# A change to a kernel

A Trainium2 kernel in Tile for eight cores. Each change is traced through the code before it is run; then its result is given, and at the end why.

## The inputs

From the reference program:

~~~python
D_MODEL = 1024
BATCH = 1
SEQ = 512
DEPTH = 1
SSM_D_INNER = 1024
SSM_HEAD_DIM = 64
SSM_HEADS = SSM_D_INNER // SSM_HEAD_DIM
SSM_GROUPS = 2
SSM_STATE = 128
SSM_CONV = 4
SSM_CHUNK = 128
SSM_XBC = SSM_D_INNER + 2 * SSM_GROUPS * SSM_STATE
SSM_NORM_EPS = 1e-5
NSA_HEADS = 16
NSA_KV_HEADS = 4
NSA_HEAD_DIM = 64
NSA_Q = NSA_HEADS * NSA_HEAD_DIM
NSA_KV = NSA_KV_HEADS * NSA_HEAD_DIM
CMP_BLOCK = 32
CMP_STRIDE = 16
CMP_HIDDEN = NSA_HEAD_DIM
SLC_BLOCK = 64
SLC_TOP_N = 16
N_LOCAL_BLOCKS = 2
FORCED_SCORE = 1e4
WINDOW = 512
SLC_Q_BLOCK = 16
WIN_Q_BLOCK = 128
ROPE_THETA = 10000.0
D_MIX = SSM_D_INNER + NSA_Q
IN_SPLITS = (SSM_D_INNER, SSM_XBC, SSM_HEADS, NSA_Q, 6 * NSA_KV, 3 * NSA_HEADS)
D_IN_PROJ = 5184
D_FF = 2816
FFN_CONV = 3
NORM_EPS = 1e-6
kernel_name = "hymba_ssd_nsa_convffn_layer"
~~~

The reference program's inputs, by name, type and shape, before any split over the cores:

~~~text
x: bfloat16 [1, 512, 1024]
norm1_g: bfloat16 [1, 1024]
w_in: bfloat16 [1, 1024, 5184]
ssm_conv_w: bfloat16 [1, 4, 1536]
ssm_conv_b: bfloat16 [1, 1536]
ssm_dt_bias: bfloat16 [1, 16]
ssm_a_log: bfloat16 [1, 16]
ssm_d: bfloat16 [1, 16]
ssm_norm_g: bfloat16 [1, 1024]
cmp_k_pos: bfloat16 [1, 32, 64]
cmp_k_w1: bfloat16 [1, 2048, 64]
cmp_k_b1: bfloat16 [1, 64]
cmp_k_w2: bfloat16 [1, 64, 64]
cmp_v_pos: bfloat16 [1, 32, 64]
cmp_v_w1: bfloat16 [1, 2048, 64]
cmp_v_b1: bfloat16 [1, 64]
cmp_v_w2: bfloat16 [1, 64, 64]
attn_norm_g: bfloat16 [1, 1024]
w_out: bfloat16 [1, 2048, 1024]
norm2_g: bfloat16 [1, 1024]
ffn_w_up: bfloat16 [1, 1024, 5632]
ffn_conv_w: bfloat16 [1, 3, 5632]
ffn_conv_b: bfloat16 [1, 5632]
ffn_w_down: bfloat16 [1, 2816, 1024]
final_norm_g: bfloat16 [1024]
~~~

## The kernel

This version passes the check below. Parts that the changes do not touch are left out, as marked.

~~~python
import numpy as np
import ml_dtypes
import concourse.bass as bass
from concourse import mybir
F = mybir.dt.float32
B = mybir.dt.bfloat16
ALU = mybir.AluOpType
ACTF = mybir.ActivationFunctionType
AX = mybir.AxisListType
ds = bass.ds
NEG = -1e30
def input_shard_spec():
    return {}
def _consts():
    bf = ml_dtypes.bfloat16
    i = np.arange(128)
    ident = np.eye(128)
    R = np.zeros((128, 128))
# ... lines 19 to 28 left out
    triu = (i[:, None] <= i[None, :]).astype(np.float64)
    maskT = np.where(i[:, None] <= i[None, :], 0.0, NEG)
    maskN = np.where(i[:, None] >= i[None, :], 0.0, NEG)
# ... lines 32 to 38 left out
    big = np.concatenate([triu, maskT, maskN, mcN, mcT, valid[:, :8]], axis=1).astype(bf)
    rope = np.concatenate([R, sel_s, R @ sel_s, sel_w, R @ sel_w], axis=1).astype(bf)
    inv = 1.0 / (10000.0 ** (np.arange(0, 64, 2) / 64.0))
    ang = t[None, :] * inv[:, None]
    cs = np.concatenate([np.tile(np.cos(ang), (4, 1)), np.tile(np.sin(ang), (4, 1))], axis=1).astype(bf)
    return ident.astype(bf), big, cs, rope
def kernel(tc, ins, outs):
    nc = tc.nc
    out = outs[0]
    PE, ACT, DVE, POOL, SP = nc.tensor, nc.scalar, nc.vector, nc.gpsimd, nc.sync
# ... lines 49 to 56 left out
    with tc.sbuf_pool(name="sb", bufs=1) as sb, tc.psum_pool(name="psp", bufs=1) as pp, \
            tc.sbuf_pool(name="wk", bufs=2) as wk, \
            tc.manual_schedule():
        def ps1(name="ps1", dt=F, shape=None):
            return pp.tile(shape or [128, 512], dt, tag="ps1", bufs=4, name=name)
        def ps2(name="ps2", dt=F, shape=None):
            return pp.tile(shape or [128, 1024], dt, tag="ps2", bufs=2, name=name)
        def rsqrt(o, i_, n, eps):
            p_ = o.shape[0]
            ACT.activation(o, i_, ACTF.Sqrt, scale=1.0 / n, bias=epst[0:p_, (0 if eps == 1e-6 else 1):(1 if eps == 1e-6 else 2)])
            DVE.reciprocal(o, o)
# ... lines 68 to 79 left out
        cs_ = sb.tile([128, 512], B, name="cs_")
        DVE.memset(cs_[64:128, :], 0.0)
        hs = sb.tile([128, 128], B, name="hs")
        DVE.memset(hs[:], 0.0)
        mpad = sb.tile([128, 3, 128], B, name="mpad")
        DVE.memset(mpad[:], 0.0)
        vca = sb.tile([128, 65], B, name="vca")
        DVE.memset(vca[:], 1.0)
        xpads = []
        for j in range(4):
            xp = sb.tile([128, 516], B, name=f"xpad{j}")
            DVE.memset(xp[:, 0:3], 0.0)
            xpads.append(xp)
        ident = sb.tile([128, 128], B, name="ident")
        prA = sb.tile([8, 128], B, name="prA")
        ACT.dma_start(out=prA[:], in_=ins["norm1_g"][0].rearrange("(a b) -> a b", b=128))
        preload(ACTF.Sqrt)
# ... lines 97 to 99 left out
        for i in range(4):
            if i == 1:
                SP.dma_start(out=ident[:], in_=ident_d[:, :])
# ... lines 103 to 108 left out
        w2 = sb.tile([128, 192], B, name="w2")
        DVE.memset(w2[:], 0.0)
# ... lines 111 to 113 left out
        fb = ins["ffn_conv_b"][0].unsqueeze(0)
# ... lines 115 to 118 left out
        cb = ins["ssm_conv_b"][0].unsqueeze(0)
        for j, off in enumerate((pid * 128, gid * 128 + 1024, gid * 128 + 1280)):
            POOL.dma_start(out=prow[4 * j:4 * j + 4, :], in_=cw[:, ds(off, 128)])
            POOL.dma_start(out=prow[12 + j:13 + j, :], in_=cb[:, ds(off, 128)])
        POOL.dma_start(out=prow[15:16, 0:64], in_=ins["cmp_k_b1"][0].unsqueeze(0))
        POOL.dma_start(out=prow[15:16, 64:128], in_=ins["cmp_v_b1"][0].unsqueeze(0))
# ... lines 125 to 128 left out
        cs = sb.tile([128, 1024], B, name="cs", tag="CSY")
# ... lines 130 to 136 left out
        SP.dma_start(out=w2[0:64, 0:64], in_=ins["cmp_k_w2"][0])
        wload(wN, 0, kvh * 64 + 3600 + 768, 64)
        SP.dma_start(out=w2[0:64, 64:128], in_=ins["cmp_k_w2"][0])
        wload(wN, 64, kvh * 64 + 3600 + 1280, 64)
        smallbc = sb.tile([128, 6], B, name="smallbc")
        for j, nm in enumerate(("ssm_dt_bias", "ssm_a_log", "ssm_d")):
            POOL.dma_start(out=smallbc[:, 2 * j:2 * j + 2],
                           in_=ins[nm][0].unsqueeze(0)[:, ds(pid * 2, 2)].to_broadcast([128, 2]))
# ... lines 145 to 148 left out
        SP.dma_start(out=w2[64:128, 128:192], in_=ins["cmp_v_w2"][0])
# ... lines 150 to 153 left out
        Rm, selsI, selsR, selwI, selwR = [ropec[:, k * 128:(k + 1) * 128] for k in range(5)]
        triu, maskT, maskN, mcN = [big[:, k * 128:(k + 1) * 128] for k in range(4)]
# ... lines 156 to 158 left out
        pt = ps2("pt", B, [128, 1024])
        PE.transpose(pt[:, 0:8], prA[:, :], ident[0:8, 0:8])
# ... lines 161 to 164 left out
        phs = [[ps1(f"php{a}{b}", B, [128, 4, 256]) for b in range(2)] for a in range(2)]
        def n1_tr(i):
            for k in range(8):
                PE.transpose(phs[i // 2][k // 4][:, k % 4, (i % 2) * 128:(i % 2) * 128 + 128], xt[i][:, k * 128:(k + 1) * 128], ident[:])
        def n1_ev(a):
            sl = slice(a * 256, (a + 1) * 256)
            for k in range(8):
                b = k // 4
                if k < 5:
                    DVE.tensor_scalar(out=hT[0][:, k, sl], in0=phs[a][b][:, k % 4, :], scalar1=pcA[:, k:k + 1], scalar2=None, op0=ALU.mult)
                else:
                    ACT.activation(hT[1][:, k - 5, sl], phs[a][b][:, k % 4, :], ACTF.Copy, scale=pcA[:, k:k + 1])
        ACT.activation(xn4[:, 0, :], xt[0], ACTF.Square, accum_out=ss[:, 0:1])
        DVE.tensor_tensor_reduce(out=xn4[:, 1, :], in0=xt[1], in1=xt[1], scale=1.0, scalar=0.0,
                                 op0=ALU.mult, op1=ALU.add, accum_out=ss[:, 1:2])
# ... lines 180 to 185 left out
        DVE.tensor_tensor_reduce(out=xn4[:, 2, :], in0=xt[2], in1=xt[2], scale=1.0, scalar=0.0,
                                 op0=ALU.mult, op1=ALU.add, accum_out=ss[:, 2:3])
        ACT.activation(xn4[:, 3, :], xt[3], ACTF.Square, accum_out=ss[:, 3:4])
        ACT.activation(rs[:], ss[:], ACTF.Sqrt, scale=1.0 / 1024, bias=epst[:, 0:1])
        DVE.reciprocal(rs[:], rs[:])
# ... lines 191 to 193 left out
        DVE.tensor_tensor(rsl[:], rs[:], rsh[:], ALU.subtract)
        w1 = sb.tile([128, 32, 128], B, name="w1", tag="w1")
        POOL.memset(w1[0:64, :, 64:128], 0.0)
        POOL.memset(w1[64:128, :, 0:64], 0.0)
        xo = sb.tile([128, 1024], B, name="xo")
        POOL.memset(xo[64:128, :], 0.0)
        vaug = sb.tile([128, 4, 2, 65], B, name="vaug")
        POOL.memset(vaug[:], 1.0)
        trf = sb.tile([128, 256], F, name="trf")
        POOL.memset(trf[:, 128:256], 1.0)
# ... lines 204 to 213 left out
        wo = sb.tile([128, 16, 1024], B, name="wo")
        wov = ins["w_out"][0].rearrange("(k p) c -> p k c", p=128)
        for j in range(4):
            SP.dma_start(out=wo[:, 4 * j:4 * j + 4, :], in_=wov[:, 4 * j:4 * j + 4, :])
# ... lines 218 to 220 left out
        for j in range(2):
            SP.dma_start(out=wu[:, :, j, :], in_=wuv[:, :, ds(pid * 352 + j * 2816, 352)])
        wd = [sb.tile([128, 8, 1024], B, name=f"wd{i}", tag=("WD0", "WD1", "WT")[i]) for i in range(3)]
        wdv = ins["ffn_w_down"][0].rearrange("(r q) c -> q r c", q=352)
        for i in range(3):
            w = min(128, 352 - 128 * i)
            SP.dma_start(out=wd[i][0:w, :, :], in_=wdv[128 * i:128 * i + w, :, :])
        def projT(c0, name, p=None):
            p = ps1(name) if p is None else p
            for k in range(8):
                PE.matmul(p[:], lhsT=wT[:, k, c0:c0 + 128], rhs=hT[k // 5][:, k % 5, :], start=(k == 0), stop=(k == 7))
            return p
        cosT = sb.tile([128, 512], F, name="cosT", tag="TMT")
        sinT = sb.tile([128, 512], F, name="sinT", tag="TCE")
        def rope_in(p, nm):
            xc = sb.tile([128, 512], B, name=f"xc_{nm}", tag=f"xc_{nm}")
            xs_ = sb.tile([128, 512], B, name=f"xs_{nm}", tag=f"xs_{nm}")
            DVE.tensor_tensor(xc[:], p[:], cosT[:], ALU.mult)
            DVE.tensor_tensor(xs_[:], p[:], sinT[:], ALU.mult)
            return xc, xs_
        def rope_mm(xc, xs_, I, R, dst):
            p = ps1("rp")
            PE.matmul(p[:], lhsT=I, rhs=xc[:], start=True, stop=False)
            PE.matmul(p[:], lhsT=R, rhs=xs_[:], start=False, stop=True)
            ACT.copy(dst, p[:])
        qT = sb.tile([128, 512], B, name="qT", tag="qT")
        kd = [sb.tile([128, 512], B, name=f"kd{j}", tag=f"kd{j}") for j in range(2)]
        kvc = sb.tile([128, 512], B, name="kvc", tag="kvc")
        xbc = [sb.tile([128, 512], B, name=f"xbc{j}", tag=f"xbc{j}") for j in range(3)]
        pc = sb.tile([128, 32], F, name="pc")
        cacc = sb.tile([128, 4, 512], F, name="cacc", tag="A8")
        cac2 = sb.tile([128, 4, 512], F, name="cac2", tag="B8")
        def conv_a(j):
            a_, c_ = cacc[:, j, :], cac2[:, j, :]
            xp = xpads[j]
            ACT.activation(a_, xp[:, 3:515], ACTF.Identity, scale=pc[:, 4 * j + 3:4 * j + 4], bias=pc[:, 12 + j:13 + j])
            ACT.activation(c_, xp[:, 1:513], ACTF.Copy, scale=pc[:, 4 * j + 1:4 * j + 2])
        def conv_d(j):
            a_, c_ = cacc[:, j, :], cac2[:, j, :]
            xp = xpads[j]
            DVE.scalar_tensor_tensor(out=a_, in0=xp[:, 2:514], scalar=pc[:, 4 * j + 2:4 * j + 3], in1=a_, op0=ALU.mult, op1=ALU.add)
            DVE.scalar_tensor_tensor(out=c_, in0=xp[:, 0:512], scalar=pc[:, 4 * j:4 * j + 1], in1=c_, op0=ALU.mult, op1=ALU.add)
            POOL.tensor_tensor(a_, a_, c_, ALU.add)
        def conv_s(j):
            ACT.activation(xbc[j][:], cacc[:, j, :], ACTF.Silu)
# ... lines 266 to 277 stand in the diff
        p = projT(0, "p_xs")
        prs = ps1("prs")
        for i in range(4):
            PE.matmul(prs[:, i * 128:(i + 1) * 128], lhsT=rsh[:, i:i + 1].to_broadcast([128, 128]), rhs=ident[:], start=True, stop=False)
            PE.matmul(prs[:, i * 128:(i + 1) * 128], lhsT=rsl[:, i:i + 1].to_broadcast([128, 128]), rhs=ident[:], start=False, stop=True)
        rsT = sb.tile([128, 512], F, name="rsT", tag="TEA")
        ACT.copy(rsT[:], prs[:])
        preload(ACTF.Silu)
        DVE.tensor_tensor(xpads[0][:, 3:515], p[:], rsT[:], ALU.mult)
        pt = ps1("pt1", B, [128, 1024])
        PE.transpose(pt[:, 0:32], prow[:, :], ident[0:32, 0:32])
        DVE.tensor_copy(pc[:], pt[:, 0:32])
        p = projT(128, "p_B")
        conv_a(0)
        DVE.tensor_tensor(xpads[1][:, 3:515], p[:], rsT[:], ALU.mult)
        conv_d(0)
        p = projT(256, "p_C")
        conv_a(1)
        DVE.tensor_tensor(xpads[2][:, 3:515], p[:], rsT[:], ALU.mult)
        conv_d(1)
        conv_s(0)
        p = projT(384, "p_z")
        sz = sb.tile([128, 512], B, name="sz", tag="sz")
        conv_a(2)
        DVE.tensor_tensor(cosT[:], cs[:, 0:512], rsT[:], ALU.mult)
        DVE.tensor_tensor(sinT[:], cs[:, 512:1024], rsT[:], ALU.mult)
        pq_ = projT(512, "p_q", ps2("p_q")[:, 0:512])
        DVE.tensor_tensor(sz[:], p[:], rsT[:], ALU.mult)
        conv_s(1)
        conv_d(2)
# ... lines 308 to 327 stand in the diff
        DVE.tensor_copy(dtb[:], smallbc[:])
# ... lines 329 to 342 stand in the diff
        PE.transpose(pt2[:, 0:32], prow2[:, :], ident[0:32, 0:32])
        for i in range(3):
            w = min(128, 352 - 128 * i)
            PE.transpose(pt2[0:w, 32 + 8 * i:40 + 8 * i], pf[:, 128 * i:128 * i + w], ident[0:8, 0:8])
        DVE.tensor_copy(pc2[:], pt2[:, 0:32])
        pcf = sb.tile([128, 24], F, name="pcf")
        DVE.tensor_copy(pcf[:, 0:16], pt2[:, 32:48])
# ... lines 350 to 412 stand in the diff
        for j in range(32):
            PE.matmul(ph[:, 32:63], lhsT=w1[:, j, :], rhs=kvc[:, j:j + 481:16], start=(j == 0), stop=(j == 31))
        hb = sb.tile([128, 1], F, name="hb")
        DVE.tensor_tensor(hb[:], ph[:, 0:1], pc[:, 15:16], ALU.add)
        hu = sb.tile([128, 31], F, name="hu")
# ... lines 418 to 488 stand in the diff
            for i in range(4):
                PE.matmul(pz[:, h, i * 32:(i + 1) * 32], lhsT=qT[hp, i * 128:(i + 1) * 128], rhs=kcT[hp, 0:32], start=(i == 0), stop=False, skip_group_check=True)
        for h in range(2):
# ... lines 492 to 518 stand in the diff
                           shared_outs=[yr[0][:], yr[1][:], h2a[0][:], h2a[1][:], r2a[:], ur[0][:], ur[1][:], ur[2][:], fin[0][:], fin[1][:]]) as cc:
            def xchg(k, o, i_, **kw):
# ... lines 521 to 527 stand in the diff
            DVE.reciprocal(gv, gv)
            vld = sb.tile([128, 1], F, name="vld")
            DVE.tensor_copy(vld[:], valid)
            for h in range(2):
                DVE.tensor_scalar(out=gate[:, 0, h, 0:1], in0=gate[:, 0, h, 0:1], scalar1=vld[:], scalar2=None, op0=ALU.mult)
            PTc = sb.tile([128, 2, 512], B, name="PTc")
            pS = ps2("pSc", F, [128, 2, 512])
            for h in range(2):
                hp = slice(64 * h, 64 * h + 64)
                PE.matmul(pS[:, h, :], lhsT=kcT[hp, :], rhs=qT[hp, :], start=True, stop=False)
# ... lines 538 to 544 stand in the diff
                isl = slice(i * 128, (i + 1) * 128)
                for h in range(2):
                    PE.matmul(po[:, h, 0, :], lhsT=PTc[:, h, isl], rhs=vca[:], start=True, stop=True)
                    for ty in range(2):
                        for kt in range(i + 1):
                            PE.matmul(po[:, h, 1 + ty, :], lhsT=PT[ty][:, kt, h, isl], rhs=vaug[:, kt, ty, :], start=(kt == 0), stop=(kt == i))
                coef = wk.tile([128, 2, 3], F, name="coef")
                DVE.reciprocal(coef[:], po[:, :, :, 64])
                DVE.tensor_tensor(coef[:], gate[:, i, :, :], coef[:], ALU.mult)
                tmp = wk.tile([128, 3, 2, 64], B, name="tmpo")
                DVE.tensor_tensor(tmp[:].rearrange("p t h d -> p h t d"), po[:, :, :, 0:64],
                                  coef[:].unsqueeze(3).to_broadcast([128, 2, 3, 64]), ALU.mult)
                return tmp
            def po2(i, tmp):
                isl = slice(i * 128, (i + 1) * 128)
                for ty in range(3):
# ... lines 561 to 567 stand in the diff
            sq = sb.tile([128, 8, 64], B, name="sq", tag="sq")
            DVE.tensor_tensor(sq[:], yr[0][:], yr[0][:], ALU.mult)
            t1 = pv(1)
            pq = ps2("pq")
            for g in range(2):
                for k in range(4):
                    PE.matmul(pq[:, g * 64:(g + 1) * 64], lhsT=ones_b[:], rhs=sq[:, 4 * g + k, :], start=(k == 0), stop=(k == 3))
            preload(ACTF.Sqrt)
            rr = sb.tile([128, 3, 64], F, name="rr")
            ACT.activation(rr[:, 0:2, :], pq[:, 0:128].rearrange("p (g t) -> p g t", g=2), ACTF.Sqrt, scale=1.0 / 512, bias=epst[:, 1:2])
            poT = ps1("poT")
            po2(0, t0)
            t2 = pv(2)
            DVE.reciprocal(rr[:, 0:2, :], rr[:, 0:2, :])
            ys = sb.tile([128, 8, 64], B, name="ys")
            DVE.tensor_tensor(ys[:].rearrange("p (g k) t -> p g k t", g=2), yr[0][:].rearrange("p (g k) t -> p g k t", g=2),
                              rr[:, 0:2, :].unsqueeze(2).to_broadcast([128, 2, 4, 64]), ALU.mult)
            po2(1, t1)
            t3 = pv(3)
            po2(2, t2)
            po2(3, t3)
            xchg(1, yr[1][:], ysend[1][:], rearrange="R p S f -> S p R f")
            pxa = ps1("pxa", F, [128, 8, 64])
            for m in range(8):
                ms = slice(m * 128, (m + 1) * 128)
                PE.matmul(pxa[:, m, :], lhsT=xo[:, ms], rhs=ident[:, 0:64], start=True, stop=False)
                for r in range(8):
                    PE.matmul(pxa[:, m, :], lhsT=wo[:, r, ms], rhs=ys[:, r, :], start=False, stop=(r == 7))
            xa = sb.tile([128, 512], F, name="xa", tag="sz")
            ACT.copy(xa[:], pxa[:].rearrange("p m t -> p (m t)"))
            sqn = sb.tile([128, 8, 64], B, name="sqn")
            DVE.tensor_tensor(sqn[:], yr[1][:], yr[1][:], ALU.mult)
            pxb = [ps1(f"pxb{j}", F, [128, 4, 64]) for j in range(2)]
            x1 = sb.tile([128, 8, 64], F, name="x1", tag="TMT")
            h2s = [sb.tile([128, 4, 64], B, name=f"h2s{j}") for j in range(2)]
            sq2 = sb.tile([128, 512], B, name="sq2", tag="cc_")
            def omm(m):
                for r in range(8):
                    PE.matmul(pxb[m // 4][:, m % 4, :], lhsT=wo[:, 8 + r, m * 128:(m + 1) * 128], rhs=yr[1][:, r, :],
                              start=(m % 4 == 0 and r == 0), stop=(m % 4 == 3 and r == 7), skip_group_check=True)
            omm(0)
            omm(1)
            pqn = ps1("pqn", F, [128, 64])
            for k in range(8):
                PE.matmul(pqn[:], lhsT=ones_b[:], rhs=sqn[:, k, :], start=(k == 0), stop=(k == 7))
            ACT.activation(rr[:, 2, :], pqn[:], ACTF.Sqrt, scale=1.0 / 1024, bias=epst[:, 0:1])
            DVE.reciprocal(rr[:, 2, :], rr[:, 2, :])
            for m in range(2, 8):
                omm(m)
            for j in range(2):
                xh = x1[:, 4 * j:4 * j + 4, :]
                DVE.tensor_tensor(xh, pxb[j][:], rr[:, 2, :].unsqueeze(1).to_broadcast([128, 4, 64]), ALU.mult)
                DVE.tensor_tensor(xh, xh, xa[:, 256 * j:256 * j + 256].rearrange("p (m t) -> p m t", t=64), ALU.add)
                DVE.tensor_tensor(h2s[j][:], xh, pc2[:, 4 * j:4 * j + 4].unsqueeze(2).to_broadcast([128, 4, 64]), ALU.mult)
                xchg(2 + j, h2a[j][:], h2s[j][:].rearrange("p m t -> p (m t)"), repeat="R p f -> S p R f")
                ACT.activation(sq2[:, 256 * j:256 * j + 256], xh.rearrange("p m t -> p (m t)"), ACTF.Square)
            pq2 = ps1("pq2", F, [128, 64])
            for m in range(8):
                PE.matmul(pq2[:], lhsT=ones_b[:], rhs=sq2[:, m * 64:(m + 1) * 64], start=(m == 0), stop=(m == 7))
            r2 = sb.tile([128, 64], F, name="r2")
# ... lines 628 to 633 stand in the diff
            us = [sb.tile([128, 512], B, name=f"us{i}", tag=("xc_q", "xs_q", "xc_k")[i]) for i in range(3)]
            DVE.memset(us[2][96:128, :], 0.0)
            upad = [xp[:, 1:515] for xp in xpads]
            pups = {}
            def up(i, j, half):
                w = min(128, 352 - 128 * i)
                if half == 0:
                    pups[i, j] = ps1("pup")
                p = pups[i, j]
                for k in range(4):
                    PE.matmul(p[0:w, :], lhsT=wu[:, 4 * half + k, j, 128 * i:128 * i + w], rhs=h2v[half][:, :, k, :],
                              start=(half == 0 and k == 0), stop=(half == 1 and k == 3))
            def uev(i, j, u_):
                w = min(128, 352 - 128 * i)
                DVE.tensor_tensor(u_[0:w, 2:514], pups[i, j][0:w, :], r2v[0:w, :], ALU.mult)
            def glu(i, g_, v_, bias):
                w = min(128, 352 - 128 * i)
                sg = sb.tile([128, 512], B, name=f"sg{i}", tag=("qT", "kd0", "kd1")[i])
                ACT.activation(sg[0:w, :], g_, ACTF.Silu, bias=bias)
                return sg
            def vconv(i, j, u_):
                c = [pcf[:, i * 8 + j * 4 + t:i * 8 + j * 4 + t + 1] for t in range(4)]
                ca = sb.tile([128, 512], B, name=f"cva{i}{j}", tag=("xbc0", "xbc1", "xbc2", "kvc")[2 * i + j])
                ACT.activation(ca[:], u_[:, 2:514], ACTF.Identity, scale=c[2], bias=c[3])
                DVE.scalar_tensor_tensor(out=ca[:], in0=u_[:, 1:513], scalar=c[1], in1=ca[:], op0=ALU.mult, op1=ALU.add)
                DVE.scalar_tensor_tensor(out=ca[:], in0=u_[:, 0:512], scalar=c[0], in1=ca[:], op0=ALU.mult, op1=ALU.add)
                return ca
            def usend(i):
                xchg(5 + i, ur[i][:], us[i][:].rearrange("p (s t) -> p s t", t=64), rearrange="R p S f -> S p R f")
            def pconv(n, i, u_):
                w = min(128, 352 - 128 * i)
                p2 = ps1("pfc")
                for t in range(3):
                    PE.matmul(p2[0:w, :], lhsT=dfc[0:w, n * 3 + t, 0:w], rhs=u_[0:w, t:t + 512], start=(t == 0), stop=(t == 2))
                return p2
            def comb(i, p2, sg):
                w = min(128, 352 - 128 * i)
                DVE.scalar_tensor_tensor(out=us[i][0:w, :], in0=p2[0:w, :], scalar=pcf[0:w, i * 8 + 7:i * 8 + 8],
                                         in1=sg[0:w, :], op0=ALU.add, op1=ALU.mult)
                usend(i)
            up(0, 0, 0)
            up(0, 1, 0)
            up(0, 0, 1)
            uev(0, 0, upad[0])
            up(0, 1, 1)
# ... lines 679 to 696 left out
            sg = glu(2, p0[0:96, :], None, pcf[0:96, 19:20])
            p2 = pconv(3, 2, upad[1])
            comb(2, p2, sg)
            preload(ACTF.Sqrt)
            pd = [ps2(f"pd{h}", F, [128, 16, 64]) for h in range(2)]
            for i in range(3):
                w = min(128, 352 - 128 * i)
                for m in range(8):
                    for r in range(8):
                        PE.matmul(pd[m // 4][:, m % 4, :], lhsT=wd[i][0:w, r, m * 128:(m + 1) * 128], rhs=ur[i][0:w, r, :],
                                  start=(i == 0 and m % 4 == 0 and r == 0), stop=(i == 2 and r == 7), skip_group_check=True)
            x2 = [sb.tile([128, 4, 64], B, name=f"x2{h}") for h in range(2)]
            sq3 = [sb.tile([128, 4, 64], B, name=f"sq3{h}") for h in range(2)]
            for h in range(2):
                DVE.tensor_tensor(x2[h][:], pd[h][:, 0:4, :], x1[:, 4 * h:4 * h + 4, :], ALU.add)
                ACT.activation(sq3[h][:], x2[h][:], ACTF.Square)
            pf3 = ps1("pf3", F, [128, 1])
            pout = [ps1(f"pout{j}", F, [128, 256]) for j in range(2)]
            for h in range(2):
                for m in range(4):
                    PE.matmul(pout[m // 2][64 * h:64 * h + 64, (m % 2) * 128:(m % 2) * 128 + 128], lhsT=x2[h][:, m, :], rhs=dgf[:, 4 * h + m, :], start=True, stop=True)
# ... lines 718 to 722 left out
            ACT.activation(r3[:], pf3[:], ACTF.Sqrt, scale=1.0 / 1024, bias=epst[:, 0:1])
            DVE.reciprocal(r3[:], r3[:])
            osb = [sb.tile([128, 256], B, name=f"osb{j}") for j in range(2)]
            DVE.tensor_scalar(out=osb[0][:], in0=pout[0][:], scalar1=r3[:], scalar2=None, op0=ALU.mult)
            ACT.activation(osb[1][:], pout[1][:], ACTF.Copy, scale=r3[:])
# ... lines 728 to 733 left out
~~~

## The check

Each version is built for the chip and then run in the instruction-level simulator with its race detector on. The run must end, and the outputs must be finite and agree with the reference within bounds. A version can fail by a data race, a semaphore race, a deadlock, NaN or inf, wrong values, a read of memory that it has not written, or a refusal by the build. The simulator fills memory that was never written with NaN and refuses most reads of bytes that still belong to an earlier tile. Tile gives a tile its slot at its first write; tiles of one tag take their slots in the order in which the code first writes them, while other ready work may be reordered; a deadlock over slots is found when the kernel is built.

## Change 1, to the kernel above

~~~diff
--- before.py
+++ after.py
@@ -266,12 +266,12 @@
         m_a = sb.tile([128, 3, 8], F, name="m_a")
         def snat(ty, i):
             L = 128 * (i + 1)
-            psn = ps2("psn", F, [128, 2, 512])
+            psn = ps2("psn", F, [128, 2, 512]) if i >= 2 else ps1("psn", F, [128, 2, 256])
             for h in range(2):
                 hp = slice(64 * h, 64 * h + 64)
-                PE.matmul(psn[:, h, 0:L], lhsT=qT[hp, i * 128:(i + 1) * 128], rhs=kd[ty][hp, 0:L], start=True, stop=False)
-            for h in range(2):
-                PE.matmul(psn[:, h, i * 128:L], lhsT=ident[:], rhs=maskN, start=False, stop=True)
+                PE.matmul(psn[:, h, 0:L], lhsT=qT[hp, i * 128:(i + 1) * 128], rhs=kd[ty][hp, 0:L], start=(i >= 2 or h == 0), stop=False, skip_group_check=i < 2)
+            for h in range(2):
+                PE.matmul(psn[:, h, i * 128:L], lhsT=ident[:], rhs=maskN, start=False, stop=True, skip_group_check=i < 2)
             return psn
         def smax(ty, i, psn):
             DVE.tensor_reduce(out=m_a[:, ty, 2 * i:2 * i + 2], in_=psn[:, :, 0:128 * (i + 1)], axis=AX.X, op=ALU.max)
@@ -308,20 +308,12 @@
         qc, qs = rope_in(pq_, "q")
         ACT.activation(sz[:], sz[:], ACTF.Silu)
         p = projT(640, "p_k", ps2("p_k")[:, 0:512])
-        kc_, ks_ = rope_in(p, "k")
         conv_s(2)
-        rope_mm(qc, qs, ident[:], Rm, qT[:])
-        p = projT(768, "p_c")
-        cc_ = sb.tile([128, 512], B, name="cc_", tag="cc_")
-        DVE.tensor_tensor(cc_[64:128, :], p[64:128, :], rsT[64:128, :], ALU.mult)
-        DVE.tensor_tensor(cc_[0:64, :], p[0:64, :], cosT[0:64, :], ALU.mult)
-        DVE.tensor_tensor(cs_[0:64, :], p[0:64, :], sinT[0:64, :], ALU.mult)
-        rope_mm(kc_, ks_, selsI, selsR, kd[0][:])
-        rope_mm(kc_, ks_, selwI, selwR, kd[1][:])
         pn = ps2("pn", F, [128, 4, 256])
         for i in range(4):
             for k in range(8):
                 PE.matmul(pn[:, i, 0:136], lhsT=hT[k // 5][:, k % 5, i * 128:(i + 1) * 128], rhs=wN[:, k, :], start=(k == 0), stop=(k == 7))
+        kc_, ks_ = rope_in(p, "k")
         dtg = sb.tile([128, 4, 8], F, name="dtg")
         DVE.tensor_tensor(dtg[:], pn[:, :, 128:136], rs[:].unsqueeze(2).to_broadcast([128, 4, 8]), ALU.mult)
         dtb = sb.tile([128, 6], F, name="dtb")
@@ -329,14 +321,67 @@
         dtr = sb.tile([128, 4, 2], F, name="dtr")
         DVE.tensor_tensor(dtr[:], dtg[:, :, 0:2], dtb[:, 0:2].unsqueeze(1).to_broadcast([128, 4, 2]), ALU.add)
         dt_ = sb.tile([128, 4, 2], F, name="dt_")
+        rope_mm(qc, qs, ident[:], Rm, qT[:])
         ACT.activation(dt_[:], dtr[:], ACTF.Softplus)
-        rope_mm(cc_, cs_, ident[:], Rm, kvc[:])
         preload(ACTF.Exp)
-        s0 = snat(0, 0); smax(0, 0, s0)
+        p = projT(768, "p_c")
+        cc_ = sb.tile([128, 512], B, name="cc_", tag="cc_")
+        DVE.tensor_tensor(cc_[64:128, :], p[64:128, :], rsT[64:128, :], ALU.mult)
+        DVE.tensor_tensor(cc_[0:64, :], p[0:64, :], cosT[0:64, :], ALU.mult)
+        DVE.tensor_tensor(cs_[0:64, :], p[0:64, :], sinT[0:64, :], ALU.mult)
+        px = ps1("px", B, [128, 2, 512])
+        for c in range(4):
+            PE.transpose(px[:, 0, c * 128:(c + 1) * 128], xbc[0][:, c * 128:(c + 1) * 128], ident[:])
+        for c in range(3):
+            PE.transpose(px[:, 1, c * 128:(c + 1) * 128], xbc[1][:, c * 128:(c + 1) * 128], ident[:])
+        rope_mm(kc_, ks_, selsI, selsR, kd[0][:])
+        rope_mm(kc_, ks_, selwI, selwR, kd[1][:])
+        ah = sb.tile([128, 2], F, name="ah")
+        ACT.activation(ah[:], dtb[:, 2:4], ACTF.Exp)
+        ge = sb.tile([128, 4, 6], F, name="ge")
+        ACT.activation(ge[:], dtg[:, :, 2:8], ACTF.Exp, scale=-1.0)
+        bn = sb.tile([128, 384], B, name="bn")
+        ACT.copy(bn[:], px[:, 1, 0:384])
         for i in range(4):
             ACT.activation(vaug[:, i, :, 0:64], pn[:, i, 0:128].rearrange("p (t d) -> p t d", t=2), ACTF.Copy, scale=rs[:, i:i + 1])
+        da = sb.tile([128, 4, 2], F, name="da")
+        da2 = da[:].rearrange("p c h -> p (c h)")
+        DVE.scalar_tensor_tensor(out=da[:], in0=dt_[:], scalar=-1.0, in1=ah[:].unsqueeze(1).to_broadcast([128, 4, 2]), op0=ALU.mult, op1=ALU.mult)
+        dah = sb.tile([128, 8], B, name="dah")
+        DVE.tensor_copy(dah[:], da2)
+        dal = sb.tile([128, 8], B, name="dal")
+        DVE.tensor_tensor(dal[:], da2, dah[:], ALU.subtract)
+        xdt = sb.tile([128, 8, 64], B, name="xdt")
+        xw = sb.tile([128, 8, 64], B, name="xw")
+        pxv = px[:, 0, :].rearrange("p (c d) -> p c d", d=64)
+        DVE.tensor_tensor(xdt[:], pxv, dt_[:].rearrange("p c h -> p (c h)").unsqueeze(2).to_broadcast([128, 8, 64]), ALU.mult)
+        POOL.tensor_copy(trf[:, 0:128], triu)
+        s0 = snat(0, 0); smax(0, 0, s0)
+        pa = ps1("pa")
+        PE.matmul(pa[:, 0:8], lhsT=trf[:, 0:128], rhs=da2, start=True, stop=True)
+        PE.matmul(pa[:, 8:16], lhsT=trf[:, 128:256], rhs=da2, start=True, stop=True)
+        rope_mm(cc_, cs_, ident[:], Rm, kvc[:])
+        acs = sb.tile([128, 24], F, name="acs")
+        DVE.tensor_scalar(out=acs[:, 0:8], in0=pa[:, 0:8], scalar1=-1.0, scalar2=None, op0=ALU.mult)
+        DVE.tensor_tensor(acs[:, 8:16], pa[:, 8:16], acs[:, 0:8], ALU.add)
+        DVE.tensor_copy(acs[:, 16:24], pa[:, 8:16])
+        edc = sb.tile([128, 16], F, name="edc")
+        ACT.activation(edc[:], acs[:, 8:24], ACTF.Exp)
         s1 = snat(0, 1); smax(0, 1, s1)
+        wdt = sb.tile([128, 8], F, name="wdt")
+        DVE.tensor_tensor(wdt[:], edc[:, 0:8], dt_[:].rearrange("p c h -> p (c h)"), ALU.mult)
         s0 = snat(0, 2); smax(0, 2, s0)
+        EA = sb.tile([128, 1024], B, name="EA", tag="TEA")
+        pA = []
+        for q in range(2):
+            pA.append(ps1(f"pA{q}"))
+            for j in range(4):
+                sl = slice(j * 128, (j + 1) * 128)
+                jj = 4 * q + j
+                PE.matmul(pA[q][:, sl], lhsT=dah[:, jj:jj + 1].to_broadcast([128, 128]), rhs=triu, start=(j == 0), stop=False, skip_group_check=True)
+                PE.matmul(pA[q][:, sl], lhsT=dal[:, jj:jj + 1].to_broadcast([128, 128]), rhs=triu, start=False, stop=(j == 3), skip_group_check=True)
+            ACT.activation(EA[:, 512 * q:512 * q + 512], pA[q][:], ACTF.Exp)
+        DVE.tensor_tensor(xw[:], pxv, wdt[:].unsqueeze(2).to_broadcast([128, 8, 64]), ALU.mult)
         s1 = snat(0, 3); smax(0, 3, s1)
         pc2 = sb.tile([128, 32], F, name="pc2")
         pt2 = ps1("pt2", B, [128, 1024])
@@ -350,63 +395,61 @@
         DVE.tensor_copy(pcf[0:96, 16:24], pt2[0:96, 48:56])
         def fold(lo, hi, eng=None):
             for k in range(lo, hi):
-                (eng or DVE).tensor_scalar(out=wo[:, k, :], in0=wo[:, k, :], scalar1=pc2[:, 8 + k:9 + k], scalar2=None, op0=ALU.mult)
-        POOL.tensor_copy(trf[:, 0:128], triu)
+                if eng is ACT:
+                    ACT.activation(wo[:, k, :], wo[:, k, :], ACTF.Copy, scale=pc2[:, 8 + k:9 + k])
+                else:
+                    (eng or DVE).tensor_scalar(out=wo[:, k, :], in0=wo[:, k, :], scalar1=pc2[:, 8 + k:9 + k], scalar2=None, op0=ALU.mult)
+        fold(4, 8, POOL)
+        seg = sb.tile([128, 1024], B, name="seg", tag="Tseg")
+        for q in range(2):
+            for j in range(4):
+                PE.matmul(pA[q][:, j * 128:(j + 1) * 128], lhsT=ident[:], rhs=maskT, start=False, stop=(j == 3), skip_group_check=True)
+            for j in range(4):
+                jj = 4 * q + j
+                ACT.activation(seg[:, jj * 128:(jj + 1) * 128], pA[q][:, j * 128:(j + 1) * 128], ACTF.Exp, bias=acs[:, jj:jj + 1])
         mTs = sb.tile([128, 3, 128], B, name="mTs")
-        fold(12, 16, POOL)
-        dfc = sb.tile([128, 12, 128], B, name="dfc", tag="DC")
-        for n, (i, j) in enumerate(((0, 1), (1, 1), (2, 0), (2, 1))):
-            w = min(128, 352 - 128 * i)
-            for t in range(3):
-                POOL.tensor_scalar(out=dfc[0:w, n * 3 + t, 0:w], in0=ident[0:w, 0:w],
-                                   scalar1=pcf[0:w, i * 8 + j * 4 + t:i * 8 + j * 4 + t + 1], scalar2=None, op0=ALU.mult)
-        dgf = sb.tile([128, 8, 128], B, name="dgf")
-        for m in range(8):
-            POOL.tensor_scalar(out=dgf[:, m, :], in0=ident[:], scalar1=pc2[:, 24 + m:25 + m], scalar2=None, op0=ALU.mult)
-        fold(0, 2)
         def mtr(ty):
             DVE.tensor_scalar(out=mpad[:, ty, 0:8], in0=m_a[:, ty, :], scalar1=-1.0, scalar2=None, op0=ALU.mult)
             p = ps1("pmT", B, [128, 1024])
             PE.transpose(p[:, 0:128], mpad[:, ty, :], ident[:])
             DVE.tensor_copy(mTs[:, ty, :], p[:, 0:128])
+        mtr(0)
         PT = [sb.tile([128, 4, 2, 512], B, name=f"PT{ty}", tag="AB"[ty] + "8") for ty in range(2)]
-        def shift(pS, ty, h, i, stop):
-            PE.matmul(pS[:, h, i * 128:(i + 1) * 128], lhsT=ident[:, 2 * i + h:2 * i + h + 1].to_broadcast([128, 128]),
-                      rhs=mTs[:, ty, :], start=False, stop=stop)
         def st(ty, kt):
-            pS = ps2("pS", F, [128, 2, 512])
             q0 = kt * 128
+            n = 512 - q0
+            pS = ps2("pS", F, [128, 2, 512]) if kt < 2 else ps1("pS", F, [128, 2, 256])
             for h in range(2):
                 hp = slice(64 * h, 64 * h + 64)
-                PE.matmul(pS[:, h, q0:512], lhsT=kd[ty][hp, q0:q0 + 128], rhs=qT[hp, q0:512], start=True, stop=False)
-            for h in range(2):
-                PE.matmul(pS[:, h, q0:q0 + 128], lhsT=ident[:], rhs=maskT, start=False, stop=False)
+                PE.matmul(pS[:, h, 0:n], lhsT=kd[ty][hp, q0:q0 + 128], rhs=qT[hp, q0:512], start=(kt < 2 or h == 0), stop=False, skip_group_check=kt >= 2)
+            for h in range(2):
+                PE.matmul(pS[:, h, 0:128], lhsT=ident[:], rhs=maskT, start=False, stop=False, skip_group_check=kt >= 2)
                 for i in range(kt, 4):
-                    shift(pS, ty, h, i, i == 3)
-            ACT.activation(PT[ty][:, kt, :, q0:512], pS[:, :, q0:512], ACTF.Exp, scale=0.125)
+                    PE.matmul(pS[:, h, (i - kt) * 128:(i - kt + 1) * 128], lhsT=ident[:, 2 * i + h:2 * i + h + 1].to_broadcast([128, 128]),
+                              rhs=mTs[:, ty, :], start=False, stop=(i == 3), skip_group_check=kt >= 2)
+            ACT.activation(PT[ty][:, kt, :, q0:512], pS[:, :, 0:n], ACTF.Exp, scale=0.125)
         s0 = snat(1, 0); smax(1, 0, s0)
-        fold(2, 4)
-        mtr(0)
         pm = ps1("pm", B, [128, 1024])
         PE.transpose(pm[:, 0:32], posr[:, :], ident[0:32, 0:32])
         posT = sb.tile([128, 32], B, name="posT")
         DVE.tensor_copy(posT[:], pm[:, 0:32])
         s1 = snat(1, 1); smax(1, 1, s1)
-        fold(4, 6)
-        ah = sb.tile([128, 2], F, name="ah")
-        ACT.activation(ah[:], dtb[:, 2:4], ACTF.Exp)
-        ge = sb.tile([128, 4, 6], F, name="ge")
-        ACT.activation(ge[:], dtg[:, :, 2:8], ACTF.Exp, scale=-1.0)
-        da = sb.tile([128, 4, 2], F, name="da")
-        da2 = da[:].rearrange("p c h -> p (c h)")
-        DVE.scalar_tensor_tensor(out=da[:], in0=dt_[:], scalar=-1.0, in1=ah[:].unsqueeze(1).to_broadcast([128, 4, 2]), op0=ALU.mult, op1=ALU.mult)
-        dah = sb.tile([128, 8], B, name="dah")
-        DVE.tensor_copy(dah[:], da2)
-        dal = sb.tile([128, 8], B, name="dal")
-        DVE.tensor_tensor(dal[:], da2, dah[:], ALU.subtract)
         st(0, 0)
+        CE = sb.tile([128, 4, 2, 128], B, name="CE", tag="TCE")
+        DVE.tensor_tensor(CE[:], EA[:].rearrange("p (c h l) -> p c h l", c=4, h=2),
+                          xbc[2][:].rearrange("p (c l) -> p c l", c=4).unsqueeze(2).to_broadcast([128, 4, 2, 128]), ALU.mult)
+        pst = ps1("pst")
+        for c in range(3):
+            PE.matmul(pst[:, c * 128:(c + 1) * 128], lhsT=bn[:, c * 128:(c + 1) * 128],
+                      rhs=xw[:, 2 * c:2 * c + 2, :].rearrange("p h d -> p (h d)"), start=True, stop=True)
+        prv = sb.tile([128, 3, 128], B, name="prv")
+        DVE.tensor_copy(prv[:, 0, :], pst[:, 0:128])
+        for c in (1, 2):
+            for h in range(2):
+                hs_ = slice(h * 64, h * 64 + 64)
+                DVE.scalar_tensor_tensor(out=prv[:, c, hs_], in0=prv[:, c - 1, hs_], scalar=edc[:, 8 + 2 * c + h:9 + 2 * c + h],
+                                         in1=pst[:, c * 128 + h * 64:c * 128 + h * 64 + 64], op0=ALU.mult, op1=ALU.add)
         s0 = snat(1, 2); smax(1, 2, s0)
-        fold(6, 8)
         ph = ps1("ph")
         for j in range(32):
             PE.matmul(ph[:, 0:1], lhsT=w1[:, j, :], rhs=posT[:, j:j + 1], start=(j == 0), stop=(j == 31))
@@ -418,71 +461,42 @@
         DVE.tensor_scalar(out=hu[:], in0=ph[:, 32:63], scalar1=hb[:], scalar2=None, op0=ALU.add)
         he = sb.tile([128, 31], F, name="he")
         ACT.activation(he[:], hu[:], ACTF.Exp, scale=-1.0)
-        s1 = snat(1, 3); smax(1, 3, s1)
-        DVE.tensor_scalar(out=he[:], in0=he[:], scalar1=1.0, scalar2=None, op0=ALU.add)
-        DVE.reciprocal(he[:], he[:])
-        DVE.tensor_tensor(hs[:, 0:31], hu[:], he[:], ALU.mult)
-        pa = ps1("pa")
-        PE.matmul(pa[:, 0:8], lhsT=trf[:, 0:128], rhs=da2, start=True, stop=True)
-        PE.matmul(pa[:, 8:16], lhsT=trf[:, 128:256], rhs=da2, start=True, stop=True)
-        acs = sb.tile([128, 24], F, name="acs")
-        DVE.tensor_scalar(out=acs[:, 0:8], in0=pa[:, 0:8], scalar1=-1.0, scalar2=None, op0=ALU.mult)
-        DVE.tensor_tensor(acs[:, 8:16], pa[:, 8:16], acs[:, 0:8], ALU.add)
-        DVE.tensor_copy(acs[:, 16:24], pa[:, 8:16])
-        edc = sb.tile([128, 16], F, name="edc")
-        ACT.activation(edc[:], acs[:, 8:24], ACTF.Exp)
-        px = ps1("px", B, [128, 2, 512])
-        for c in range(4):
-            PE.transpose(px[:, 0, c * 128:(c + 1) * 128], xbc[0][:, c * 128:(c + 1) * 128], ident[:])
-        for c in range(3):
-            PE.transpose(px[:, 1, c * 128:(c + 1) * 128], xbc[1][:, c * 128:(c + 1) * 128], ident[:])
-        bn = sb.tile([128, 384], B, name="bn")
-        ACT.copy(bn[:], px[:, 1, 0:384])
         st(0, 1)
-        mtr(1)
-        wdt = sb.tile([128, 8], F, name="wdt")
-        DVE.tensor_tensor(wdt[:], edc[:, 0:8], dt_[:].rearrange("p c h -> p (c h)"), ALU.mult)
-        xdt = sb.tile([128, 8, 64], B, name="xdt")
-        xw = sb.tile([128, 8, 64], B, name="xw")
-        pxv = px[:, 0, :].rearrange("p (c d) -> p c d", d=64)
-        DVE.tensor_tensor(xw[:], pxv, wdt[:].unsqueeze(2).to_broadcast([128, 8, 64]), ALU.mult)
-        DVE.tensor_tensor(xdt[:], pxv, dt_[:].rearrange("p c h -> p (c h)").unsqueeze(2).to_broadcast([128, 8, 64]), ALU.mult)
-        pA = ps2("pA")
-        for j in range(8):
-            sl = slice(j * 128, (j + 1) * 128)
-            PE.matmul(pA[:, sl], lhsT=dah[:, j:j + 1].to_broadcast([128, 128]), rhs=triu, start=(j % 4 == 0), stop=False, skip_group_check=True)
-            PE.matmul(pA[:, sl], lhsT=dal[:, j:j + 1].to_broadcast([128, 128]), rhs=triu, start=False, stop=(j % 4 == 3), skip_group_check=True)
-        EA = sb.tile([128, 1024], B, name="EA", tag="TEA")
-        ACT.activation(EA[:], pA[:], ACTF.Exp)
-        pk2 = ps1("pk2")
-        PE.matmul(pk2[:, 0:128], lhsT=w2[:, 0:128], rhs=hs[:], start=True, stop=True)
-        PE.matmul(pk2[:, 128:192], lhsT=hs[:], rhs=w2[:, 128:192], start=True, stop=True)
-        kcT = sb.tile([128, 128], B, name="kcT")
-        DVE.tensor_copy(kcT[:], pk2[:, 0:128])
-        DVE.tensor_copy(vca[:, 0:64], pk2[:, 128:192])
-        pst = ps1("pst")
-        for c in range(3):
-            PE.matmul(pst[:, c * 128:(c + 1) * 128], lhsT=bn[:, c * 128:(c + 1) * 128],
-                      rhs=xw[:, 2 * c:2 * c + 2, :].rearrange("p h d -> p (h d)"), start=True, stop=True)
-        prv = sb.tile([128, 3, 128], B, name="prv")
-        DVE.tensor_copy(prv[:, 0, :], pst[:, 0:128])
         pcb = ps1("pcb")
         for c in range(4):
             sl = slice(c * 128, (c + 1) * 128)
             PE.matmul(pcb[:, sl], lhsT=xbc[1][:, sl], rhs=xbc[2][:, sl], start=True, stop=True)
-        for j in range(8):
-            PE.matmul(pA[:, j * 128:(j + 1) * 128], lhsT=ident[:], rhs=maskT, start=False, stop=(j % 4 == 3), skip_group_check=True)
-        seg = sb.tile([128, 1024], B, name="seg", tag="Tseg")
-        for j in range(8):
-            ACT.activation(seg[:, j * 128:(j + 1) * 128], pA[:, j * 128:(j + 1) * 128], ACTF.Exp, bias=acs[:, j:j + 1])
-        for c in (1, 2):
-            for h in range(2):
-                hs_ = slice(h * 64, h * 64 + 64)
-                DVE.scalar_tensor_tensor(out=prv[:, c, hs_], in0=prv[:, c - 1, hs_], scalar=edc[:, 8 + 2 * c + h:9 + 2 * c + h],
-                                         in1=pst[:, c * 128 + h * 64:c * 128 + h * 64 + 64], op0=ALU.mult, op1=ALU.add)
-        CE = sb.tile([128, 4, 2, 128], B, name="CE", tag="TCE")
-        DVE.tensor_tensor(CE[:], EA[:].rearrange("p (c h l) -> p c h l", c=4, h=2),
-                          xbc[2][:].rearrange("p (c l) -> p c l", c=4).unsqueeze(2).to_broadcast([128, 4, 2, 128]), ALU.mult)
+        MT = sb.tile([128, 4, 2, 128], B, name="MT", tag="TMT")
+        DVE.tensor_tensor(MT[:], seg[:].rearrange("p (c h l) -> p c h l", c=4, h=2),
+                          pcb[:].rearrange("p (c l) -> p c l", c=4).unsqueeze(2).to_broadcast([128, 4, 2, 128]), ALU.mult)
+        DVE.tensor_scalar(out=he[:], in0=he[:], scalar1=1.0, scalar2=None, op0=ALU.add)
+        DVE.reciprocal(he[:], he[:])
+        DVE.tensor_tensor(hs[:, 0:31], hu[:], he[:], ALU.mult)
+        s1 = snat(1, 3); smax(1, 3, s1)
+        fold(0, 2, ACT)
+        st(0, 2)
+        py = ps1("py")
+        for c in range(4):
+            for h in range(2):
+                o_ = py[64 * h:64 * h + 64, c * 128:(c + 1) * 128]
+                PE.matmul(o_, lhsT=xdt[:, 2 * c + h, :], rhs=MT[:, c, h, :], start=True, stop=(c == 0))
+                if c > 0:
+                    PE.matmul(o_, lhsT=prv[:, c - 1, h * 64:h * 64 + 64], rhs=CE[:, c, h, :], start=False, stop=True)
+        pk2 = ps1("pk2")
+        PE.matmul(pk2[:, 0:128], lhsT=w2[:, 0:128], rhs=hs[:], start=True, stop=True)
+        PE.matmul(pk2[:, 128:192], lhsT=hs[:], rhs=w2[:, 128:192], start=True, stop=True)
+        mtr(1)
+        kcT = sb.tile([128, 128], B, name="kcT")
+        DVE.tensor_copy(kcT[:], pk2[:, 0:128])
+        DVE.tensor_copy(vca[:, 0:64], pk2[:, 128:192])
+        dcol = sb.tile([128, 1], F, name="dcol")
+        DVE.tensor_copy(dcol[0:64, :], dtb[0:64, 4:5])
+        DVE.tensor_copy(dcol[64:128, :], dtb[64:128, 5:6])
+        ysend = [sb.tile([128, 8, 64], B, name=f"ysend{b}") for b in range(2)]
+        yt = sb.tile([128, 512], F, name="yt", tag="CSY")
+        DVE.scalar_tensor_tensor(out=yt[:], in0=xbc[0][:], scalar=dcol[:], in1=py[:], op0=ALU.mult, op1=ALU.add)
+        DVE.tensor_tensor(ysend[0][:], yt[:].rearrange("p (s t) -> p s t", t=64), sz[:].rearrange("p (s t) -> p s t", t=64), ALU.mult)
+        st(0, 3)
         pz = ps2("pcn", F, [128, 2, 512])
         for h in range(2):
             hp = slice(64 * h, 64 * h + 64)
@@ -492,27 +506,14 @@
             PE.matmul(pz[:, h, 0:128], lhsT=ident[:], rhs=mcN, start=False, stop=True, skip_group_check=True)
         DVE.tensor_reduce(out=m_a[:, 2, :].rearrange("p (i h) -> p h i", h=2),
                           in_=pz[:, :, 0:128].rearrange("p h (i n) -> p h i n", n=32), axis=AX.X, op=ALU.max)
-        st(0, 2)
-        MT = sb.tile([128, 4, 2, 128], B, name="MT", tag="TMT")
-        DVE.tensor_tensor(MT[:], seg[:].rearrange("p (c h l) -> p c h l", c=4, h=2),
-                          pcb[:].rearrange("p (c l) -> p c l", c=4).unsqueeze(2).to_broadcast([128, 4, 2, 128]), ALU.mult)
-        dcol = sb.tile([128, 1], F, name="dcol")
-        DVE.tensor_copy(dcol[0:64, :], dtb[0:64, 4:5])
-        DVE.tensor_copy(dcol[64:128, :], dtb[64:128, 5:6])
-        mtr(2)
-        fold(8, 10)
-        st(0, 3)
-        py = ps1("py")
-        for c in range(4):
-            for h in range(2):
-                o_ = py[64 * h:64 * h + 64, c * 128:(c + 1) * 128]
-                PE.matmul(o_, lhsT=xdt[:, 2 * c + h, :], rhs=MT[:, c, h, :], start=True, stop=(c == 0))
-                if c > 0:
-                    PE.matmul(o_, lhsT=prv[:, c - 1, h * 64:h * 64 + 64], rhs=CE[:, c, h, :], start=False, stop=True)
-        ysend = [sb.tile([128, 8, 64], B, name=f"ysend{b}") for b in range(2)]
-        yt = sb.tile([128, 512], F, name="yt", tag="CSY")
-        DVE.scalar_tensor_tensor(out=yt[:], in0=xbc[0][:], scalar=dcol[:], in1=py[:], op0=ALU.mult, op1=ALU.add)
-        DVE.tensor_tensor(ysend[0][:], yt[:].rearrange("p (s t) -> p s t", t=64), sz[:].rearrange("p (s t) -> p s t", t=64), ALU.mult)
+        dfc = sb.tile([128, 12, 128], B, name="dfc", tag="DC")
+        def dfcb(lo, hi):
+            for n, (i, j) in list(enumerate(((0, 1), (1, 1), (2, 0), (2, 1))))[lo:hi]:
+                w = min(128, 352 - 128 * i)
+                for t in range(3):
+                    POOL.tensor_scalar(out=dfc[0:w, n * 3 + t, 0:w], in0=ident[0:w, 0:w],
+                                       scalar1=pcf[0:w, i * 8 + j * 4 + t:i * 8 + j * 4 + t + 1], scalar2=None, op0=ALU.mult)
+        dgf = sb.tile([128, 8, 128], B, name="dgf")
         finw = sb.tile([128, 2, 8, 256], B, name="finw", tag="w1")
         fin = [finw[:, j, :, :] for j in range(2)]
         with tc.collective(replica_groups=[list(range(8))], sems=10,
@@ -521,7 +522,13 @@
                 inc = cc.remote_dma_broadcast_einops(o, i_, remote_sem=cc.sems[k], **kw)
                 cc.wait_inc(cc.sems[k], inc, acquire=[o])
             xchg(0, yr[0][:], ysend[0][:], rearrange="R p S f -> S p R f")
+            dfcb(0, 4)
+            for m in range(4):
+                POOL.tensor_scalar(out=dgf[:, m, :], in0=ident[:], scalar1=pc2[:, 24 + m:25 + m], scalar2=None, op0=ALU.mult)
             st(1, 0)
+            mtr(2)
+            fold(2, 4, ACT)
+            fold(8, 10)
             gate = sb.tile([128, 4, 2, 3], F, name="gate")
             gv = gate[:].rearrange("p i h t -> p i (h t)")
             DVE.tensor_scalar(out=gv, in0=ge[:], scalar1=1.0, scalar2=None, op0=ALU.add)
@@ -538,7 +545,8 @@
             for h in range(2):
                 PE.matmul(pS[:, h, :], lhsT=ident[:], rhs=mcT, start=False, stop=False)
                 for i in range(4):
-                    shift(pS, 2, h, i, i == 3)
+                    PE.matmul(pS[:, h, i * 128:(i + 1) * 128], lhsT=ident[:, 2 * i + h:2 * i + h + 1].to_broadcast([128, 128]),
+                              rhs=mTs[:, 2, :], start=False, stop=(i == 3))
             ACT.activation(PTc[:], pS[:], ACTF.Exp, scale=0.125)
             def pv(i):
                 po = ps1("po", F, [128, 2, 3, 65])
@@ -561,7 +569,7 @@
                     PE.matmul(poT[:, isl], lhsT=tmp[:, ty, :, :].rearrange("p h d -> p (h d)"), rhs=ident[:], start=(ty == 0), stop=(ty == 2))
                 ACT.copy(ysend[1][:, 2 * i:2 * i + 2, :], poT[:, isl].rearrange("p (s t) -> p s t", t=64))
             st(1, 1)
-            fold(10, 12)
+            fold(10, 16)
             st(1, 2)
             t0 = pv(0)
             st(1, 3)
@@ -628,6 +636,8 @@
             ACT.activation(r2[:], pq2[:], ACTF.Sqrt, scale=1.0 / 1024, bias=epst[:, 0:1])
             preload(ACTF.Silu)
             DVE.reciprocal(r2[:], r2[:])
+            for m in range(4, 8):
+                POOL.tensor_scalar(out=dgf[:, m, :], in0=ident[:], scalar1=pc2[:, 24 + m:25 + m], scalar2=None, op0=ALU.mult)
             xchg(4, r2a[:], r2[:], repeat="R p f -> S p R f")
             h2v = [h2a[j][:].rearrange("p r (k t) -> p r k t", k=4) for j in range(2)]
             r2v = r2a[:].rearrange("p r t -> p (r t)")
~~~

### Trace

1. Hunks in order.
 - `snat`: for i<2 the score tile moves from ps2 (`[128,2,512]`, one bank per head) to ps1 (`[128,2,256]`, both heads in one 2 KiB bank). `start` is true only for h=0.
 - The k and c rotations, the px transposes, da, pa, acs, EA, xdt and xw move earlier. pA becomes two ps1 tiles.
 - `fold` gains an ACT branch. seg and `mtr(0)` move earlier.
 - `st`: columns now start at 0. For kt>=2 it uses a ps1 `[128,2,256]` tile with the same start scheme.
 - CE, pst, prv, pcb, MT, py, pk2 and yt move earlier. dfc and dgf building moves later, and `shift` is inlined for pSc.
 - The fold ranges change, and dgf 4..7 is built after r2.

2. ps2 slots (2 bufs): p_q, p_k, pn. p_q is last read by `rope_in(pq_, "q")`, which precedes pn, so pn takes that slot. p_k stays live because `kc_, ks_ = rope_in(p, "k")` now follows the pn matmuls. In between, `p` is not rebound, so the rotation reads p_k. Two tiles are live, and the next ps2 write is `snat(0, 2)`, after the vaug copies. No cycle.

3. ps1 slots (4 bufs). px lives from the transposes to `DVE.tensor_tensor(xw[:], pxv, wdt...`. The psn, pa and rp tiles between are each drained by a smax, by acs or by `ACT.copy(dst, p[:])`. At the EA loop, px, pA0 and pA1 are live: three. After xw, pt2 joins pA0 and pA1: three. Later py, pk2 and pmT make three, and pk2 and py are both read before `st(0, 3)` takes a slot. No fifth live tile appears, so a slot deadlock is not found.

4. Shared SBUF tags. EA reuses TEA (rsT), whose last printed read is `cc_[64:128, :]`, before EA. CE reuses TCE (sinT), last read by `cs_[0:64, :]`. MT reuses TMT (cosT), last read by the `cc_[0:64, :]` line. All three reads stand earlier. Other users of Tseg and DC, if any, are in left-out lines; no finding rests on them.

5. Moved reads. da needs ah and dt_, both ACT outputs written above it. pa needs `trf[:, 0:128]`, copied by POOL just before, and columns 128:256, set by memset. wdt reads `edc[:, 0:8]` after the Exp. prv reads edc, pst and xw, all present. pk2 reads hs after `DVE.tensor_tensor(hs[:, 0:31], ...)`, and ph reads kvc after its rope_mm. py reads xdt, MT, prv and CE, all written above. Each has its writer.

6. pA accumulation: j=0 starts the bank, and each later jj overwrites clear columns. After EA is read, maskT is added with `start=False`; the bits remain set, so it adds. seg for q=0 uses acs columns 0..3 and for q=1 columns 4..7. Values agree with the old form.

7. Fold coverage: 4..7 on POOL, 0..1 and 2..3 on ACT, 8..9 and 10..15 on DVE. Each k in 0..15 occurs exactly once. pxa and omm read `wo` later. dfcb(0,4) covers all four n. dgf 0..3 and 4..7 are both written before pout. POOL reads SBUF only. These close.

8. Does the second head in `snat` get the right values without a start? For i=0, h=0 writes columns 0:128 with start, clearing the whole bank's bits. h=1 writes columns 256:384 with clear bits and overwrites. For i=1, L=256 and the heads fill 0:256 and 256:512. The masks then add at `i * 128:L`. smax reads 0:L only. By values in issue order this is sound.

9. Do those two matmuls run in issue order against the bank? h=0 has `hp = slice(0, 64)` and h=1 `hp = slice(64, 128)`: operands `qT[hp, ...]` and `kd[ty][hp, ...]` begin at partitions 0 and 64, so they occupy row groups 0-63 and 64-127 of the array. The Trainium skill's TensorE page says matmuls in distinct row groups run concurrently, starting about 4 ns apart. Its PSUM page says different row tiles must not access one PSUM bank at the same time, that software has to order them, and that such writes into one bank and quadrant raise the collision error. Both outputs here cover 128 partitions of the same ps1 bank.

10. Is there an ordering line? The h=0 and h=1 matmuls are adjacent in the loop; the K=128 mask matmuls come after both. Tile gives two TensorE instructions of one tile queue order only, which does not separate row tiles. `skip_group_check=i < 2` only silences the group check. In the old form head h was at a 512-float stride, hence its own bank, so the two row tiles never met.

11. How often? `snat(0,0)` is the first, with 128-column streams far longer than 4 ns, so the overlap is certain. It recurs in snat(0,1), snat(1,0) and snat(1,1). In `st`, kt=2 has n=256 and kt=3 has n=128, again with both heads in one ps1 bank, for ty=0 and ty=1: eight places in all. For kt<2 and for pcn and pSc, each head keeps its own bank, which is clean.

12. Does any other pair do likewise? In pt2, prow2 (32 rows) and pf (8 rows) both start at partition 0, so they share a row group. py and pout separate their heads by output partitions, with full-height K. pA, pst, pcb and pk2 use K=128. No printed place in the earlier version puts disjoint row tiles in one bank.

13. Written regions: psn 0:L and pS 0:n are fully written before being read. PT receives `q0:512`, and pv reads only kt<=i. No unwritten read is seen.

14. Weighing: slots, tags, values and coverage close. What remains is the unordered pair of row-tile writes into one bank, first at `snat(0, 0)` and present on every schedule. The forecast is a PSUM bank conflict reported as a race. The residual doubt is whether the check models two TensorE writes from different row tiles; if it does not, the version should pass.

Verdict before the run: it fails with a data race (chance of passing: 32 in 100).

### Result

The version failed with a data race.

~~~text
concourse.bass_interp.WorkerRaceCondition: Worker process crashed during simulation: 1 (exit code 1), 2 (exit code 1), 3 (exit code 1), 4 (exit code 1), 5 (exit code 1), 6 (exit code 1), 7 (exit code 1), 8 (exit code 1)
Worker 1 raised bass_rust.PsumBankConflict: PSUM bank conflict (core 0): PE WRITE(psn_513) and the earlier PE WRITE(psn_513) both use PSUM bank 5, partitions 0-31, and nothing orders them: the earlier instruction is PE instruction #288 and engine PE is only synchronized with PE instructions through #282. PSUM collision: two Tensor Engine matmuls from different row tiles (stationary operands at SBUF partitions 0 and 64, tiling mode 64x128) write the same PSUM bank quadrant (partitions 0-127 and 0-127) without ordering. The PE array runs different row tiles of one tiling mode concurrently; on tr [cut]
Prior Instruction I-514 :  PE Matmult wait:S[Activation_88]>=26 out=[dt.float32@psn_513_set:[[512, 128], [1, 128]]] in=[dt.bfloat16@kd0_305_set:[[512, 64], [1, 128]], dt.bfloat16@qT_304_set:[[512, 64], [1, 128]]] start_tensor_calc=True stop_tensor_calc=False tile_size=(64, 128) tile_position=(0, 0) ldweights=False  layer=timed_kernel
Current Instruction I-515 :  PE Matmult out=[dt.float32@psn_513_set+256:[[512, 128], [1, 128]]] in=[dt.bfloat16@kd0_305_set+32768:[[512, 64], [1, 128]], dt.bfloat16@qT_304_set+32768:[[512, 64], [1, 128]]] start_tensor_calc=False stop_tensor_calc=False tile_size=(64, 128) tile_position=(64, 0) ldweights=False  layer=timed_kernel
Prior Instruction Traceback:
File "kernel.py", line 359, in kernel
s0 = snat(0, 0); smax(0, 0, s0)
File "kernel.py", line 272, in snat
PE.matmul(psn[:, h, 0:L], lhsT=qT[hp, i * 128:(i + 1) * 128], rhs=kd[ty][hp, 0:L], start=(i >= 2 or h == 0), stop=False, skip_group_check=i < 2)
~~~

## Trying a fix

Steps 9 to 11 found this. The message's I-514 and I-515 are the h=0 and h=1 score matmuls of `snat(0, 0)`, from partitions 0 and 64, both into `psn_513` in bank 5, the second at offset 256. `st` with kt 2 and 3 repeats the slip, so both helpers need one bank per head.

~~~diff
--- before.py
+++ after.py
@@ -267,10 +267,10 @@
         def snat(ty, i):
             L = 128 * (i + 1)
-            psn = ps2("psn", F, [128, 2, 512]) if i >= 2 else ps1("psn", F, [128, 2, 256])
+            psn = ps2("psn", F, [128, 2, 512])
             for h in range(2):
                 hp = slice(64 * h, 64 * h + 64)
-                PE.matmul(psn[:, h, 0:L], lhsT=qT[hp, i * 128:(i + 1) * 128], rhs=kd[ty][hp, 0:L], start=(i >= 2 or h == 0), stop=False, skip_group_check=i < 2)
-            for h in range(2):
-                PE.matmul(psn[:, h, i * 128:L], lhsT=ident[:], rhs=maskN, start=False, stop=True, skip_group_check=i < 2)
+                PE.matmul(psn[:, h, 0:L], lhsT=qT[hp, i * 128:(i + 1) * 128], rhs=kd[ty][hp, 0:L], start=True, stop=False)
+            for h in range(2):
+                PE.matmul(psn[:, h, i * 128:L], lhsT=ident[:], rhs=maskN, start=False, stop=True)
             return psn
         def smax(ty, i, psn):
@@ -419,13 +419,13 @@
             q0 = kt * 128
             n = 512 - q0
-            pS = ps2("pS", F, [128, 2, 512]) if kt < 2 else ps1("pS", F, [128, 2, 256])
+            pS = ps2("pS", F, [128, 2, 512])
             for h in range(2):
                 hp = slice(64 * h, 64 * h + 64)
-                PE.matmul(pS[:, h, 0:n], lhsT=kd[ty][hp, q0:q0 + 128], rhs=qT[hp, q0:512], start=(kt < 2 or h == 0), stop=False, skip_group_check=kt >= 2)
-            for h in range(2):
-                PE.matmul(pS[:, h, 0:128], lhsT=ident[:], rhs=maskT, start=False, stop=False, skip_group_check=kt >= 2)
+                PE.matmul(pS[:, h, 0:n], lhsT=kd[ty][hp, q0:q0 + 128], rhs=qT[hp, q0:512], start=True, stop=False)
+            for h in range(2):
+                PE.matmul(pS[:, h, 0:128], lhsT=ident[:], rhs=maskT, start=False, stop=False)
                 for i in range(kt, 4):
                     PE.matmul(pS[:, h, (i - kt) * 128:(i - kt + 1) * 128], lhsT=ident[:, 2 * i + h:2 * i + h + 1].to_broadcast([128, 128]),
-                              rhs=mTs[:, ty, :], start=False, stop=(i == 3), skip_group_check=kt >= 2)
+                              rhs=mTs[:, ty, :], start=False, stop=(i == 3))
             ACT.activation(PT[ty][:, kt, :, q0:512], pS[:, :, 0:n], ACTF.Exp, scale=0.125)
         s0 = snat(1, 0); smax(1, 0, s0)
~~~

With a 512-float stride each head has its own bank and its own start, so the two row tiles never share one. The eight tiles move to ps2, whose two slots are free: p_k and pn are read before `snat(0, 0)`, and every psn and pS is drained before the next ps2 tile is written. ps1 only loses tiles. The rest of the large reordering stays; a second fault in it, perhaps over left-out tag users, is the remaining risk. Chance of passing: 85 in 100.

The patched version passed the check.

The pass confirms that one bank per head in both helpers clears the reported conflict, and shows no second fault behind it; the patched version was not run on a chip. The patch cures the fault. It gives up the change's ps1 placement of eight score tiles, which now take turns in two ps2 slots; the rest of the change stays. No other printed place needs mending. The `st` edits were not tested alone.

## Why change 1 failed

The deciding rule comes from the Trainium skill's PSUM page: different row tiles may not write one bank at the same time, and software must order them. Issue order does not. Before the change, the shape `[128, 2, 512]` gave each head one full bank.

A chip would be harmed: the page gives error 1004 at four or more columns per matmul, and these stream 128 or more.

The trace in hindsight. The forecast was right. Steps 9 and 10 decided it, and the result settles step 14's doubt, since the check does model two TensorE writes from different row tiles.

Step 1 is false in two places. "The k and c rotations" move later, not earlier: `rope_in(p, "k")` and the `p_c` projection now follow the `pn` matmuls, where they used to precede them. Nor does pk2 "move earlier": it stood before `pst` and `st(0, 2)` and now follows `st(0, 2)` and `py`. Neither bears on the fault. Step 5 is inexact on `prv`: it reads edc and pst, and it is the `pst` matmuls that read xw, which is written before them, so the conclusion stands.

Step 11's eight places recount correctly. The message shows the first of them; the other seven were never reached in the failing run, and the patched version mends all eight together. Step 4 noted unseen users of Tseg and DC, if any, without relying on them.

To carry over. When a change packs two matmul outputs into one PSUM bank, compare the start partitions of their stationary operands: different row tiles of one tiling mode that write the same bank quadrant need separate banks, or a wait or an explicit drain between them, whatever `start` or `skip_group_check` says.
